# A change to a kernel

A Trainium2 kernel in raw Bass. Each change is traced through the code before it is run; then its result is given, and at the end why.

## The inputs

From the reference program:

~~~python
D_MODEL = 2048
BATCH = 1
SEQ = 128
DEPTH = 1
DEC_BATCH = 1
DEC_SEQ = 128
PAST_LEN = 128
GRID_W = 64
H_A = 8
DK_A = 128
DV_A = 128
CONV_K = 3
CHUNK = 64
H_B = 8
DQK_B = 64
DV_B = 2 * DQK_B
Q_BLOCK = 128
ROPE_BASE = 10000.0
N_GROUPS = 4
E_PER_GROUP = 8
N_EXPERTS = N_GROUPS * E_PER_GROUP
TOP_K = 2
D_FF_E = D_MODEL // 4
EPS = 1e-6
QKV_A = 2 * H_A * DK_A + H_A * DV_A
IN_SIZES = (QKV_A, H_A * DV_A, 2 * H_A, 2 * H_A, H_B * 2 * DQK_B, H_B * 2 * DQK_B, H_B * DV_B, 2 * D_MODEL)
N_IN = QKV_A + H_A * DV_A + 4 * H_A + 2 * H_B * 2 * DQK_B + H_B * DV_B + 2 * D_MODEL
F32 = jnp.float32
kernel_name = 'hybrid_deltanet_diffattn_hmoe_dit_step'
~~~

The reference program's inputs, by name, type and shape:

~~~text
x_prompt: float32 [1, 128, 2048]
x_sample: float32 [1, 128, 2048]
c: float32 [1, 2048]
state_delta: float32 [1, 1, 2, 8, 128, 128]
cache_k: float32 [1, 1, 8, 128, 128]
cache_v: float32 [1, 1, 8, 128, 128]
c_ctx: float32 [2048]
w_ada: float32 [1, 2048, 12288]
b_ada: float32 [1, 12288]
norm_mix: float32 [1, 2048]
norm_ffn: float32 [1, 2048]
w_in: float32 [1, 2048, 11296]
conv_a: float32 [1, 3, 3072]
a_log: float32 [1, 2, 8]
dt_bias: float32 [1, 2, 8]
onorm_a: float32 [1, 128]
lam: float32 [1, 4, 64]
subln_b: float32 [1, 128]
w_up_a: float32 [1, 1024, 2048]
w_up_b: float32 [1, 1024, 2048]
w_o: float32 [1, 2048, 2048]
w_rg: float32 [1, 2048, 4]
b_rg: float32 [1, 4]
w_re: float32 [1, 2048, 32]
b_re: float32 [1, 32]
w_e_gate: float32 [1, 32, 2048, 512]
w_e_up: float32 [1, 32, 2048, 512]
w_e_down: float32 [1, 32, 512, 2048]
norm_final: float32 [2048]
~~~

## The kernel

This version passes the check below. Parts that the changes do not touch are left out, as marked.

~~~python
from contextlib import ExitStack
import numpy as np
import concourse.bass as bass
from concourse import mybir
F32 = mybir.dt.float32
I32 = mybir.dt.int32
ALU = mybir.AluOpType
ACT = mybir.ActivationFunctionType
AX = mybir.AxisListType.X
P = 128
NP = 2
D = 2048
KT = D // P
H = 8
HD = H * P
GW = 64
NG, EG = 4, 8
NE = NG * EG
FF = 512
EPS = 1e-6
LAM_INIT = 0.2
SLOTS = 8
SW = 2048
CAP = 64
PAIRS = NE // 2
MAX_SLABS = NP * P // CAP
LEVELS = 7
QKV_A = 3 * HD
R_IN = 4
R_BG = R_IN + 7
BG_ADA = [3, 3, 4, 4, 2, 2, 5, 5]
R_GM = R_BG + 16
R_UPA, R_UPB, R_O, R_MOE = R_GM + 8, R_GM + 10, R_GM + 12, R_GM + 16
HW = SW // 2
UNITS = 96
C_ID, C_ONE, C_U, C_SU, C_IOTA, C_SEL, C_COS, C_SIN, C_TIE, C_THR, C_SEL2 = (
    0, 128, 256, 512, 640, 704, 960, 1024, 1088, 1096, 1099)
C_N = 1104
A_CONV, A_GATE, A_QB, A_OBT, A_OAT, A_TMP, A_N = 0, 6144, 8192, 14336, 16384, 18432, 24324
# ... lines 40 to 53 left out
    for half, pos in enumerate((i // GW, i % GW)):
# ... lines 55 to 61 left out
    lv = np.zeros((P, LEVELS, 2, P), np.float32)
# ... lines 63 to 69 left out
def program(nc, x_prompt, x_sample, c, state_delta, cache_k, cache_v, c_ctx, w_ada, b_ada, norm_mix, norm_ffn,
# ... lines 71 to 74 left out
    with ctx:
        sb = lambda name, *shape, dt=F32: ctx.enter_context(nc.sbuf_tensor(name, [P, *shape], dt))
        sem = lambda name: ctx.enter_context(nc.semaphore(name))
        ring = sb("ring", SLOTS, SW)
        hT = sb("hT", KT, NP * P)
        gate_rows = sb("gate_rows", 2, D)
        cst = sb("cst", C_N)
        arena = sb("arena", A_N)
        silu_cT = sb("silu_cT", KT, 32)
        cT = sb("cT", NP, KT)
        vecT = sb("vecT", P)
        cw = sb("cw", 3, 24)
# ... lines 87 to 90 left out
        alog = sb("alog", 16)
# ... lines 92 to 97 left out
        ba = sb("ba", NP, 32)
        sc = sb("sc", 2, 48)
        beta = sb("beta", NP, 16)
# ... lines 101 to 104 left out
        lam_t = sb("lam_t", 8)
# ... lines 106 to 109 left out
        ps = ctx.enter_context(nc.psum_tensor("ps", [P, 8, 512], F32))
        ident = cst[:, C_ID:C_ID + P]
        ones = cst[:, C_ONE:C_ONE + P]
        U = [cst[:, C_U + d * P:C_U + (d + 1) * P] for d in range(2)]
# ... lines 114 to 116 left out
        def ar(at, n):
            return arena[:, at:at + n]
        def heads(ap):
            return ap.rearrange("p (h d) -> p h d", d=P)
        def per_head(ap, n=P):
            return ap.unsqueeze(2).to_broadcast([P, ap.shape[1], n])
        def over_heads(ap, m=H):
            return ap.unsqueeze(1).to_broadcast([P, m, ap.shape[1]])
        def banks(a, n):
            return ps[:, a:a + n, :].rearrange("p b n -> p (b n)")
# ... lines 127 to 130 left out
        convT = ar(A_CONV, 6144).rearrange("p (m t) -> p m t", t=NP * P)
        gateS = ar(A_GATE, 2048).rearrange("p (a n) -> p a n", a=NP)
        qkvb = ar(A_QB, 6144).rearrange("p (s a n) -> p s a n", s=3, a=NP)
        obT = ar(A_OBT, 2048).rearrange("p (h t) -> p h t", t=NP * P)
        oaT = ar(A_OAT, 2048).rearrange("p (h t) -> p h t", t=NP * P)
        slot_full = [sem(f"slot_full{j}") for j in range(SLOTS)]
        slot_used = [sem(f"slot_used{j}") for j in range(SLOTS)]
        round_done = slot_used[SLOTS - 1]
# ... lines 139 to 149 left out
        xn_ready = sem("xn_ready")
        xn_turned = sem("xn_turned")
        hT_saved = sem("hT_saved")
        ba_done = sem("ba_done")
        ba_saved = sem("ba_saved")
        conv_mid = sem("conv_mid")
        in_saved = sem("in_saved")
        conv_done = sem("conv_done")
        dve_step = sem("dve_step")
        act_step = sem("act_step")
        kv_out = sem("kv_out")
        bag_exp = sem("bag_exp")
        bag_dve = sem("bag_dve")
        bag_ready = sem("bag_ready")
# ... lines 164 to 195 left out
        dl_M = sem("dl_M")
        dl_X = sem("dl_X")
        dl_Xs = sem("dl_Xs")
        dl_Y = sem("dl_Y")
        dl_T = sem("dl_T")
        dl_S0 = sem("dl_S0")
        dl_S0r = sem("dl_S0r")
        dl_R = sem("dl_R")
# ... lines 204 to 264 left out
        E_, Aqk, At, X_, T_, Tt = (heads(ar(A_QB + n * 1024, 1024)) for n in range(6))
        M_, V_, O_, K_ = (heads(ar(A_TMP + n * 1024, 1024)) for n in range(4))
        lvl = ar(A_TMP + 4096, LEVELS * 256).rearrange("p (n d i) -> p n d i", n=LEVELS, d=2)
# ... lines 268 to 288 left out
        def router(*shape):
            n = int(np.prod(shape))
            rt_at[0] += n
            t = rt[:, rt_at[0] - n:rt_at[0]]
            return t.rearrange("p (a b) -> p a b", a=shape[0]) if len(shape) > 1 else t
# ... lines 294 to 309 left out
        IN_COLS = [0, 1024, 2048, 3072, 4128, 5152, 6176]
        GM_COL = 7200
# ... lines 312 to 314 left out
            def load(j, r, dst, src):
                if r > 0:
                    sp.wait_ge(slot_used[j], r)
                sp.dma_start(dst, src).then_inc(slot_full[j], 16)
# ... lines 319 to 374 left out
        def _(pe):
            def full(j, r):
                pe.wait_ge(slot_full[j], 16 * (r + 1))
            def turn_norm(n):
                src = (xin, xn2)[n]
                for b in range(8):
                    for kk in range(2):
                        for p in range(NP):
                            last = pe.transpose(ps[:, b, (2 * kk + p) * P:(2 * kk + p + 1) * P],
                                                src[:, p, (2 * b + kk) * P:(2 * b + kk + 1) * P], ident)
                    last.then_inc(xn_turned, 1)
# ... lines 386 to 388 left out
            def turn_mod(s):
                pe.wait_ge(ada_saved, s + 1)
                for k in range(KT):
                    last = pe.matmul(ps[:, 4 * s, 2 * k:2 * k + 2], ada_rows[:, s, k * P:(k + 1) * P], sel2,
                                     start=True, stop=True)
                last.then_inc(mod_turned, 1)
            pe.wait_ge(silu_ready, 2)
            for s in range(2):
                if s == 1:
                    pe.wait_ge(vec_saved, 3)
                for q in range(4):
                    for j in range(4):
                        full((4 * q + j) % SLOTS, 2 * s + q // 2)
                    for n in range(4):
                        for j in range(4):
# ... lines 404 to 407 left out
                            if n == 3:
                                mm.then_inc(slot_used[k % SLOTS], 1)
                if s == 1:
                    turn_mod(0)
# ... lines 412 to 415 left out
            turn_norm(0)
            pe.wait_ge(hT_saved, 8)
            pe.wait_ge(small_in, 16 * 10)
            for p in range(NP):
                for k in range(KT):
                    mm = pe.matmul(ps[:, 7, 32 * p:32 * p + 32], hT[:, k, p * P:(p + 1) * P], w_ba[:, k, :],
                                   start=(k == 0), stop=(k == KT - 1))
            mm.then_inc(ba_done, 1)
            def in_group(n, r, turned):
                b0 = 4 * (n % 2)
                for j in range(SLOTS):
                    full(j, r)
                    w = ring[:, j, :].rearrange("p (k n) -> p k n", k=2)
                    for kk in range(2):
                        k = 2 * j + kk
                        if turned:
                            for m in range(8):
                                mm = pe.matmul(ps[:, b0 + m // 2, 256 * (m % 2):256 * (m % 2) + 256],
                                               w[:, kk, m * P:(m + 1) * P], hT[:, k, :],
                                               start=(k == 0 and m % 2 == 0), stop=(k == KT - 1),
                                               skip_group_check=True)
                        else:
                            for p in range(NP):
                                for h in range(2):
                                    mm = pe.matmul(ps[:, b0 + 2 * p + h, :], hT[:, k, p * P:(p + 1) * P],
                                                   w[:, kk, h * 512:(h + 1) * 512], start=(k == 0), stop=(k == KT - 1))
                    mm.then_inc(slot_used[j], 1)
                return mm
            for n in range(7):
                if n == 1:
                    pe.wait_ge(ba_saved, 1)
                if n >= 2:
                    pe.wait_ge(in_saved, n - 1)
                in_group(n, R_IN + n, n < 3)
            unit = [0]
            def stream(n):
                for u in range(unit[0], min(unit[0] + n, UNITS)):
                    grp, part = (u // 4, u % 4) if u < 32 else (8 + (u - 32) // 8, (u - 32) % 8)
                    b0 = 4 + 2 * (grp % 2)
                    if part == 0:
                        if grp == 0:
                            pe.wait_ge(in_saved, 6)
                        elif grp == 1:
                            pe.wait_ge(in_saved, 7)
                        else:
                            pe.wait_ge(bg_saved, grp - 1)
                        if 2 <= grp < 6:
                            pe.wait_ge(bg_kept, grp - 1)
                    if grp < 8:
                        for j in range(4):
                            full((4 * part + j) % SLOTS, R_BG + 2 * grp + part // 2)
                        for n2 in range(2):
                            for j in range(4):
                                k = 4 * part + j
                                mm = pe.matmul(ps[32 * j:32 * j + 32, b0 + n2, :], silu_cT[:, k, :],
                                               ring[:, k % SLOTS, n2 * 512:(n2 + 1) * 512], start=(part == 0),
                                               stop=(part == 3), tile_position=(0, 32 * j))
                                if n2 == 1:
                                    mm.then_inc(slot_used[k % SLOTS], 1)
                        if part == 2 and 1 <= grp < 5:
                            pe.wait_ge(bg_saved, grp)
                            for k in range(8):
                                mm = pe.matmul(ps[:, 4 + 2 * ((grp - 1) % 2), 2 * k:2 * k + 2],
                                               row_q[:, grp - 1, k * P:(k + 1) * P], sel2, start=True, stop=True)
                            mm.then_inc(bg_turned, 1)
                    else:
                        full(part, R_GM + grp - 8)
                        w = ring[:, part, 0:HW].rearrange("p (k n) -> p k n", k=2)
                        for kk in range(2):
                            for p in range(NP):
                                k = 2 * part + kk
                                mm = pe.matmul(ps[:, b0 + p, :], hT[:, k, p * P:(p + 1) * P], w[:, kk, :],
                                               start=(k == 0), stop=(k == KT - 1))
                        mm.then_inc(slot_used[part], 1)
                unit[0] += n
# ... lines 491 to 567 left out
            def each_head(bank, lhs, rhs):
                for h in range(H):
                    mm = pe.matmul(ps[:, bank + h // 4, (h % 4) * P:(h % 4 + 1) * P], lhs(h), rhs(h),
                                   start=True, stop=True)
                return mm
            for p in range(NP):
# ... lines 574 to 585 left out
                for d in range(2):
# ... lines 587 to 590 left out
                    for b in range(2):
                        mm = pe.matmul(ps[:, b, :], ones, At[:, 4 * b:4 * b + 4, :], start=True, stop=True)
                    mm.then_inc(dl_gcb, 1)
                    for b in range(2):
                        pe.matmul(ps[:, 2 + b, :], ones, Aqk[:, 4 * b:4 * b + 4, :], start=True, stop=True)
                    pe.wait_ge(dl_diff, n + 1)
                    each_head(0, kTh, kTh).then_inc(dl_gram, 1)
                    stream(1)
                    pe.wait_ge(dl_A, 2 * n + 1)
                    each_head(0, kTh, qTh).then_inc(dl_gram, 1)
                    if p == 1:
                        pe.wait_ge(dl_A, 2 * n + 1)
                        pe.wait_ge(s0_in, 16 * (d + 1))
                        each_head(2, kTh, lambda h: K_[:, h, :]).then_inc(dl_S0, 1)
                        pe.wait_ge(dl_A, 2 * n + 2)
                        each_head(0, qTh, lambda h: K_[:, h, :]).then_inc(dl_S0, 1)
                        stream(1)
                        pe.wait_ge(dl_S0r, 2 * d + 2)
                    else:
                        pe.wait_ge(dl_A, 2 * n + 2)
                    for lv in range(LEVELS):
                        pe.wait_ge(dl_M, LEVELS * n + lv + 1)
                        each_head(0, lambda h: M_[:, h, :], lambda h: ident if lv == 0 else T_[:, h, :]).then_inc(dl_X, 1)
                        if lv:
                            pe.wait_ge(dl_Xs, (LEVELS - 1) * n + lv)
                            if lv < LEVELS - 1:
                                each_head(2, lambda h: Tt[:, h, :], lambda h: X_[:, h, :])
                            each_head(0, lambda h: X_[:, h, :], lambda h: Tt[:, h, :]).then_inc(dl_Y, 1)
                        stream(1)
                    pe.wait_ge(dl_T, n + 1)
                    pe.wait_ge(dl_R, n + 1)
                    each_head(2, lambda h: Tt[:, h, :], lambda h: E_[:, h, :]).then_inc(dl_V, 1)
                    stream(1)
                    pe.wait_ge(dl_Vs, n + 1)
                    each_head(0, lambda h: Aqk[:, h, :], lambda h: M_[:, h, :]).then_inc(dl_O, 1)
                    if p == 0:
                        stream(1)
                        pe.wait_ge(dl_Vd, d + 1)
                        each_head(2, lambda h: K_[:, h, :], lambda h: X_[:, h, :]).then_inc(dl_S, 1)
                stream(2)
                pe.wait_ge(dl_on, p + 1)
# ... lines 632 to 634 left out
            def spread_gate(n, first, bank, done):
                for p in range(NP):
                    if first + p > 0:
                        pe.wait_ge(gt_saved, first + p)
                    for b in range(4):
                        last = pe.matmul(ps[:, bank + b, :], sel_row[p], gate_rows[:, n, b * 512:(b + 1) * 512],
                                         start=True, stop=True)
                    last.then_inc(done, 1)
                    stream(2)
# ... lines 644 to 712 left out
            def gather(half, t):
                if half == 0:
                    pe.wait_ge(mo_P, t)
                for k in range(8 * half, 8 * half + 8):
                    for p in range(NP):
                        mm = pe.matmul(ps[:, 3 + k // 4, (k % 4) * P:(k % 4 + 1) * P], h2[:, p, k * P:(k + 1) * P],
                                       onehot[:, p, :], start=(p == 0), stop=(p == 1))
                mm.then_inc(mo_gath, 1)
            def scatter(v):
                pe.wait_ge(mo_dns, v)
                pe.wait_ge(mo_PTs, v)
                for j in range(8):
                    if j >= 4:
                        pe.wait_ge(mo_ys, v * 8 + (j - 3))
                    pe.matmul(ps[:, 3 + j % 4, :], ohT[:, j // 4, :], oe[:, (j % 4) * 512:(j % 4 + 1) * 512],
                              start=True, stop=True).then_inc(mo_y, 1)
            def expand(part, v):
                for q in range(4):
                    for e in range(2):
                        pe.wait_ge(slot_full[2 * q + e], (v * 3 + (R_MOE - 3 + part + 1)) * 16)
                    for kk in range(4):
                        for e in range(2):
                            k = 4 * q + kk
                            mm = pe.matmul(ps[CAP * e:CAP * e + CAP, part, :], hg[:, k, CAP * e:CAP * e + CAP],
                                           ring[:, 2 * q + e, kk * 512:(kk + 1) * 512],
                                           start=(k == 0), stop=(k == KT - 1))
                            if kk == 3:
                                mm.then_inc(slot_used[2 * q + e], 1)
# ... lines 741 to 778 left out
        def _(dve):
            count = [0]
            def step(ins):
                ins.then_inc(dve_step, 1)
                count[0] += 1
                dve.wait_ge(dve_step, count[0])
            tt, ts, stt, red = dve.tensor_tensor, dve.tensor_scalar, dve.scalar_tensor_tensor, dve.tensor_reduce
            MUL, ADD, SUB, MAX, EQ = ALU.mult, ALU.add, ALU.subtract, ALU.max, ALU.is_equal
            roots = [0]
            def rsqrt_mean(ssq, out, n):
                w = ssq.shape[1]
                ts(ms[:, 0:w], ssq, 1.0 / n, EPS, MUL, ADD).then_inc(ms_ready, 1)
                roots[0] += 1
                dve.wait_ge(root_ready, roots[0])
                step(dve.reciprocal(out, rs[:, 0:w]))
# ... lines 794 to 808 left out
            def scaled_gain(n):
                gain = vecT[:, 96 + 16 * n:112 + 16 * n].unsqueeze(2).to_broadcast([P, KT, NP])
                step(stt(modA[:, n, :, :], mod[:, 3 * n + 1, :, :], 1.0, gain, ADD, MUL))
            scaled_gain(0)
            def modulate(n):
                for b in range(8):
                    out = hT[:, 2 * b:2 * b + 2, :].rearrange("p k (a t) -> p (k a) t", a=NP)
                    a = modA[:, n, 2 * b:2 * b + 2, :].rearrange("p k a -> p (k a)")
                    s = mod[:, 3 * n, 2 * b:2 * b + 2, :].rearrange("p k a -> p (k a)")
                    dve.wait_ge(xn_turned, 8 * n + b + 1)
                    step(tt(out, heads(ps[:, b, :]), per_head(a), MUL))
                    tt(out, out, per_head(s), ADD).then_inc(hT_saved, 1)
            modulate(0)
            dve.wait_ge(ba_done, 1)
            dve.tensor_copy(ba[:, :, :], ps[:, 7, 0:64].rearrange("p (a n) -> p a n", a=NP)).then_inc(ba_saved, 1)
            dve.wait_ge(ba_saved, 1)
            dve.wait_ge(small_in, 16 * 10)
# ... lines 826 to 832 left out
            step(red(lam_t[:, 1:2], lamv[:, 2, :], AX, ADD))
            step(ts(subln[:, :], subln[:, :], 1.0 - LAM_INIT, None, MUL))
            stt(sp_, al, -1.0, al, MUL, MAX).then_inc(bag_dve, 1)
            def conv(n):
                dve.wait_ge(conv_mid, n + 1)
                for m in range(8):
                    src = ps[:, 4 * (n % 2) + m // 2, 256 * (m % 2):256 * (m % 2) + 256].rearrange("p (a t) -> p a t", a=NP)
                    dst = convT[:, 8 * n + m, :].rearrange("p (a t) -> p a t", a=NP)
                    step(stt(dst[:, :, 1:P], src[:, :, 0:P - 1], cw[:, 0, 8 * n + m:8 * n + m + 1], dst[:, :, 1:P], MUL, ADD))
                    last = stt(dst[:, :, 0:P - 1], src[:, :, 1:P], cw[:, 2, 8 * n + m:8 * n + m + 1], dst[:, :, 0:P - 1], MUL, ADD)
                last.then_inc(in_saved, 1)
            for n in range(3):
                conv(n)
            dve.wait_ge(bag_exp, 1)
            step(ts(sc[:, :, 0:32], sc[:, :, 0:32], 1.0, None, ADD))
            step(tt(lam_t[:, 2:3], lam_t[:, 0:1], lam_t[:, 1:2], SUB))
            step(ts(lam_t[:, 2:3], lam_t[:, 2:3], LAM_INIT, None, ADD))
            dve.reciprocal(beta[:, :, :], sg_).then_inc(bag_dve, 1)
            dve.wait_ge(bag_exp, 2)
            step(stt(al, al, 0.0, sp_, MAX, ADD))
            step(stt(g[:, :, :], al, -1.0, over_heads(alog[:, :], NP), MUL, MUL))
            dve.tensor_copy(sc[:, 0, 32:33], g[:, 0, 0:1]).then_inc(bag_ready, 1)
            for p in range(NP):
                nk = 1 + p
                dve.wait_ge(in_saved, 7)
                if p == 1:
                    dve.wait_ge(at_pT, 1)
# ... lines 860 to 873 left out
                K = nk * P
# ... lines 875 to 878 left out
                for r in range(nk):
# ... lines 880 to 884 left out
                    tt(c5[:, :, hn * r:hn * (r + 1), :], scores, mx3.unsqueeze(3).to_broadcast([P, 2, hn, K]),
                       SUB).then_inc(at_cent, 1)
                dve.wait_ge(at_exp, p + 1)
                step(red(den[:, :], c4, AX, ADD))
                step(dve.reciprocal(den[:, :], den[:, :]))
                step(ts(den[:, 8:16], den[:, 8:16], lam_t[:, 2:3], None, MUL))
                step(tt(c4, c4, per_head(den[:, :], K), MUL))
                tt(c4[:, 0:8, :], c4[:, 0:8, :], c4[:, 8:16, :], SUB).then_inc(at_prob, 1)
                dve.wait_ge(at_o_saved, p + 1)
                step(tt(o_sq, o_b, o_b, MUL))
                step(red(mx[:, 0:8], heads(o_sq), AX, ADD))
                rsqrt_mean(mx[:, 0:8], den[:, 0:8], P)
                step(tt(heads(o_b), heads(o_b), per_head(den[:, 0:8]), MUL))
                tt(heads(o_b), heads(o_b), over_heads(subln[:, :]), MUL).then_inc(at_on, 1)
            dve.wait_ge(conv_done, 3)
            dve.wait_ge(at_scores, 3)
            dve.wait_ge(kv_out, 32)
            dve.wait_ge(at_oT, 2)
# ... lines 903 to 911 left out
            step(dve.tensor_copy(gc[:, :], ps[:, 0, 0:48]))
            tt(gc[:, 32:48], gc[:, 32:48], gc[:, 0:16], SUB).then_inc(gc_saved, 1)
            dve.wait_ge(gc_saved, 1)
            dve.wait_ge(gc_exp, 1)
            dve.wait_ge(lv_in, 16)
            for p in range(NP):
                for d in range(2):
# ... lines 919 to 935 left out
                    step(tt(At, heads(banks(0, 2)), E_, MUL))
                    tt(At, At, heads(banks(2, 2)), MUL).then_inc(dl_A, 1)
                    dve.wait_ge(dl_gram, 2 * n + 2)
                    tt(Aqk, heads(banks(0, 2)), E_, MUL).then_inc(dl_A, 1)
                    dve.wait_ge(dl_A, 2 * n + 2)
                    if p == 0:
                        dve.wait_ge(tok_saved, 1)
                        tt(E_, V_, per_head(beta[:, p, hd]), MUL).then_inc(dl_R, 1)
                    else:
                        egcp = per_head(egc[:, 16 + 8 * d:24 + 8 * d])
                        dve.wait_ge(tok_saved, 2)
                        dve.wait_ge(dl_S0, 2 * d + 1)
                        tt(E_, heads(banks(2, 2)), egcp, MUL).then_inc(dl_S0r, 1)
                        dve.wait_ge(dl_S0r, 2 * d + 1)
                        step(tt(E_, V_, E_, SUB))
                        tt(E_, E_, per_head(beta[:, p, hd]), MUL).then_inc(dl_R, 1)
                        dve.wait_ge(dl_S0, 2 * d + 2)
                        if d == 0:
                            tt(O_, heads(banks(0, 2)), egcp, MUL).then_inc(dl_S0r, 1)
                        else:
                            step(tt(M_, heads(banks(0, 2)), egcp, MUL))
                            tt(O_, O_, M_, ADD).then_inc(dl_S0r, 1)
                        dve.wait_ge(dl_S0r, 2 * d + 2)
                    if n in (1, 2):
                        dve.wait_ge(st_out, 16 * n)
                    for lv in range(LEVELS):
                        tt(M_, At, over_heads(lvl[:, lv, d, :]), MUL).then_inc(dl_M, 1)
                        dve.wait_ge(dl_X, LEVELS * n + lv + 1)
                        if lv == 0:
                            dve.wait_ge(dl_M, LEVELS * n + 1)
                            tt(T_, over_heads(ident), heads(banks(0, 2)), SUB)
                            step(tt(Tt, over_heads(ident), M_, SUB))
                        else:
                            dve.wait_ge(dl_Y, (LEVELS - 1) * n + lv)
                            if lv < LEVELS - 1:
                                tt(T_, T_, heads(banks(2, 2)), SUB)
                                step(tt(Tt, Tt, heads(banks(0, 2)), SUB))
                            else:
                                tt(Tt, Tt, heads(banks(0, 2)), SUB).then_inc(dl_T, 1)
                    if p == 0:
                        dve.wait_ge(dl_Vs, n + 1)
                        tt(X_, M_, per_head(egl[:, hd]), MUL).then_inc(dl_Vd, 1)
                    dve.wait_ge(dl_O, n + 1)
                    if n == 0:
# ... lines 980 to 987 left out
                step(tt(O_, O_, over_heads(onorm[:, :]), MUL))
                tt(O_, O_, heads(gateS[:, p, :]), MUL).then_inc(dl_on, 1)
                if p == 0:
                    dve.wait_ge(dl_oT, 1)
            def spread(n, first, bank, dst):
                for p in range(NP):
                    dve.wait_ge(gt_done, first + p + 1)
                    dve.wait_ge(gt_in, 16 * (first + 2))
                    tt(dst[:, p, :], dst[:, p, :], banks(bank, 4), ADD).then_inc(gt_saved, 1)
            spread(0, 0, 0, gt_b)
            dve.wait_ge(bg_kept, 4)
# ... lines 999 to 1038 left out
            def first_max(out, vals, top, t, n):
                step(red(top, vals, AX, MAX))
                step(tt(t, vals, per_head(top, n), EQ))
                step(tt(t, t, over_heads(cst[:, C_TIE:C_TIE + n], NP), MUL))
                step(red(r_tm, t, AX, MAX))
                step(tt(out, t, per_head(r_tm, n), EQ))
# ... lines 1045 to 1093 left out
            def one_hots(at, t):
                pos4 = r_pos[:, :, bass.ds(at, 2)].unsqueeze(3).to_broadcast([P, NP, 2, CAP])
                comb4 = r_comb[:, :, bass.ds(at, 2)].unsqueeze(3).to_broadcast([P, NP, 2, CAP])
                tt(oh4, iota4, pos4, EQ).then_inc(mo_oh, 1)
                dve.wait_ge(mo_oh, t)
                tt(ohc4, oh4, comb4, MUL).then_inc(mo_P, 1)
            def gathered_back(v):
                dve.wait_ge(mo_ys, v * 8)
                for j in range(8):
                    dve.wait_ge(mo_y, v * 8 + (j - 7))
                    tt(yacc_b[:, j, :], yacc_b[:, j, :], ps[:, 3 + j % 4, :], ADD).then_inc(mo_ys, 1)
# ... lines 1105 to 1135 left out
        def _(act):
            A = act.activation
            roots = [0]
            def root(w):
                roots[0] += 1
                act.wait_ge(ms_ready, roots[0])
                A(rs[:, 0:w], ms[:, 0:w], ACT.Sqrt).then_inc(root_ready, 1)
            def bcast(row):
                return row.partition_broadcast(P)
            act.dma_start(cst[:, :], consts).then_inc(boot_in, 16)
            for p, src in enumerate((c_ctx, c[0])):
                act.dma_start(cT[:, p, :], src.rearrange("(p k) -> p k", k=KT)).then_inc(boot_in, 16)
            act.dma_start(vec_rows[0:96, :], b_ada[0].rearrange("(r q) -> r q", q=P)).then_inc(boot_in, 16)
            act.dma_start(vec_rows[96:112, :], norm_mix[0].rearrange("(r q) -> r q", q=P)).then_inc(boot_in, 16)
# ... lines 1150 to 1156 left out
            for dst, src in ((alog[:, :], a_log[0].rearrange("a h -> (a h)")), (dtb[:, :], dt_bias[0].rearrange("a h -> (a h)")),
                             (lamv[:, :, :].rearrange("p a b -> p (a b)"), lam[0].rearrange("a h -> (a h)")),
                             (onorm[:, :], onorm_a[0]), (subln[:, :], subln_b[0]),
                             (b_rt[:, 0:NG], b_rg[0]), (b_rt[:, NG:], b_re[0])):
                act.dma_start(dst, bcast(src)).then_inc(small_in, 16)
            act.wait_ge(boot_in, 16 * 9)
            act.wait_ge(vec_saved, 1)
            for p in range(NP):
                A(silu_cT[:, :, p], cT[:, p, :], ACT.Silu).then_inc(silu_ready, 1)
            for p in range(NP):
                A(ar(8192 + 2048 * p, 2048), xin[:, p, :], ACT.Square, accum_out=mx[:, p:p + 1]).then_inc(ssq_ready, 1)
            root(2)
            for s in range(2):
                act.wait_ge(round_done, 2 * s + 2)
                A(ada_rows[:, s, :], banks(4 * s, 4), ACT.Copy).then_inc(ada_saved, 1)
            act.wait_ge(hT_saved, 8)
            act.dma_start(heads(cv), cache_v[0, 0].rearrange("h t d -> t h d")).then_inc(at_in, 16)
            act.wait_ge(vec_saved, 3)
            for n in range(3):
                act.wait_ge(round_done, R_IN + n + 1)
                for m in range(8):
                    last = A(convT[:, 8 * n + m, :], ps[:, 4 * (n % 2) + m // 2, 256 * (m % 2):256 * (m % 2) + 256],
                             ACT.Identity, scale=cw[:, 1, 8 * n + m:8 * n + m + 1])
                last.then_inc(conv_mid, 1)
                act.wait_ge(in_saved, n + 1)
                y = convT[:, 8 * n:8 * n + 8, :].rearrange("p m t -> p (m t)")
                A(y, y, ACT.Silu).then_inc(conv_done, 1)
            act.wait_ge(round_done, R_IN + 4)
            A(gateS.rearrange("p a n -> p (a n)"), banks(4, 4), ACT.Silu).then_inc(in_saved, 1)
            act.wait_ge(bag_dve, 1)
            A(sc[:, 0, 0:32].rearrange("p (a n) -> p a n", a=NP), ba[:, :, 0:16], ACT.Exp, scale=-1.0)
            A(sc[:, 1, 0:32], sc[:, 1, 0:32], ACT.Exp, scale=-1.0)
            A(alog[:, :], alog[:, :], ACT.Exp)
            A(lam_t[:, 0:2], lam_t[:, 0:2], ACT.Exp).then_inc(bag_exp, 1)
            act.wait_ge(bag_dve, 2)
            A(sc[:, 1, 0:32], sc[:, 1, 0:32], ACT.Ln).then_inc(bag_exp, 1)
            for n in range(4, 7):
                act.wait_ge(round_done, R_IN + n + 1)
                A(qkvb[:, n - 4, :, :].rearrange("p a n -> p (a n)"), banks(4 * (n % 2), 4), ACT.Copy).then_inc(in_saved, 1)
            act.wait_ge(in_saved, 7)
            act.dma_start(new_k[0, 0].rearrange("h t d -> t h d"), heads(qkvb[:, 1, 0, :])).then_inc(kv_out, 16)
            act.dma_start(new_v[0, 0].rearrange("h t d -> t h d"), heads(qkvb[:, 2, 0, :])).then_inc(kv_out, 16)
            unit = [0]
            def keep(n):
                for u in range(unit[0], min(unit[0] + n, UNITS)):
                    grp, part = (u // 4, u % 4) if u < 32 else (8 + (u - 32) // 8, (u - 32) % 8)
                    if grp < 8 and part == 2 and 1 <= grp < 5:
                        act.wait_ge(bg_turned, grp)
                        half = (grp - 1) % 2
                        A(mod[:, 3 + (grp - 1) // 2, 8 * half:8 * half + 8, :].rearrange("p k a -> p (k a)"),
                          ps[:, 4 + 2 * ((grp - 1) % 2), 0:16], ACT.Copy).then_inc(bg_kept, 1)
                    if grp < 8 and part == 3:
                        act.wait_ge(round_done, R_BG + 2 * grp + 2)
                        A(row_q[:, grp % 4, :], banks(4 + 2 * (grp % 2), 2), ACT.Copy).then_inc(bg_saved, 1)
                    elif grp >= 8 and part == 7:
                        act.wait_ge(round_done, R_GM + grp - 8 + 1)
                        A(ring[:, grp - 8, HW:SW], banks(4 + 2 * (grp % 2), 2), ACT.Copy).then_inc(bg_saved, 1)
                unit[0] += n
            keep(1)
            for p in range(NP):
                nk = 1 + p
                if p == 1:
                    act.wait_ge(at_on, 1)
                    act.dma_start(heads(ck), cache_k[0, 0].rearrange("h t d -> t h d")).then_inc(at_in, 16)
                t0 = 2 * p
                act.wait_ge(at_turned, t0 + 1)
                A(qT.rearrange("p h t -> p (h t)"), banks(0, 2), ACT.Copy).then_inc(at_saved, 1)
                act.wait_ge(at_turned, t0 + 2)
                A(kT.rearrange("p h t -> p (h t)"), banks(2, 2), ACT.Copy).then_inc(at_saved, 1)
# ... lines 1226 to 1285 left out
            def load_gate_bias(section, dst):
                for p in range(NP):
                    act.dma_start(dst[:, p, :], bcast(b_ada[0, section * D:(section + 1) * D])).then_inc(gt_in, 16)
# ... lines 1289 to 1313 left out
            def save_gathered(half, t):
                act.wait_ge(mo_gath, t * 2 + (half - 1))
                A(hg[:, 8 * half:8 * half + 8, :].rearrange("p k s -> p (k s)"), banks(3 + 2 * half, 2),
                  ACT.Copy).then_inc(mo_gaths, 1)
# ... lines 1318 to 1341 left out
_INS = ['x_prompt', 'x_sample', 'c', 'state_delta', 'cache_k', 'cache_v', 'c_ctx', 'w_ada', 'b_ada', 'norm_mix',
        'norm_ffn', 'w_in', 'conv_a', 'a_log', 'dt_bias', 'onorm_a', 'lam', 'subln_b', 'w_up_a', 'w_up_b', 'w_o',
        'w_rg', 'b_rg', 'w_re', 'b_re', 'w_e_gate', 'w_e_up', 'w_e_down', 'norm_final']
_OUTS = [(1, P, D), (1, P, D), (1, 1, 2, H, P, P), (1, 1, H, P, P), (1, 1, H, P, P)]
def kernel(**inputs):
# ... lines 1347 to 1352 left out
    for name, a in given.items():
        arrays[f"in_{name}_dram"] = a
        args.append(nc.dram_tensor(f"in_{name}_dram", a.shape, mybir.dt.from_np(a.dtype), kind="ExternalInput").ap())
    for i, shape in enumerate(_OUTS):
        args.append(nc.dram_tensor(f"out_{i}_dram", shape, F32, kind="ExternalOutput").ap())
# ... lines 1358 to 1361 left out
~~~

## The check

Each version is built for the chip and then run in the instruction-level simulator with its race detector on. The run must end, and the outputs must be finite and agree with the reference within bounds. A version can fail by a data race, a semaphore race, a deadlock, NaN or inf, wrong values, a read of memory that it has not written, or a refusal by the build. The simulator fills memory that was never written with NaN and refuses most reads of bytes that still belong to an earlier tile.

## Change 1, to the kernel above

~~~diff
--- before.py
+++ after.py
@@ -3,6 +3,7 @@
 import concourse.bass as bass
 from concourse import mybir
 F32 = mybir.dt.float32
+F32R = mybir.dt.float32r
 I32 = mybir.dt.int32
 ALU = mybir.AluOpType
 ACT = mybir.ActivationFunctionType
@@ -77,8 +78,14 @@
         sem = lambda name: ctx.enter_context(nc.semaphore(name))
         ring = sb("ring", SLOTS, SW)
         hT = sb("hT", KT, NP * P)
+        with nc.sbuf_tensor("w_hi", [P, 2, 1024], F32R) as w_hi, nc.sbuf_tensor("w_lo", [P, 2, 1024], F32R) as w_lo:
+            pass
         gate_rows = sb("gate_rows", 2, D)
         cst = sb("cst", C_N)
+        with nc.sbuf_tensor("arena_start", [P, A_OBT], F32), \
+                nc.sbuf_tensor("hT_hi", [P, KT, NP * P], F32R) as hT_hi, \
+                nc.sbuf_tensor("hT_lo", [P, KT, NP * P], F32R) as hT_lo:
+            pass
         arena = sb("arena", A_N)
         silu_cT = sb("silu_cT", KT, 32)
         cT = sb("cT", NP, KT)
@@ -150,6 +157,11 @@
         xn_ready = sem("xn_ready")
         xn_turned = sem("xn_turned")
         hT_saved = sem("hT_saved")
+        hi_x = sem("hi_x")
+        lo_x = sem("lo_x")
+        hi_w = sem("hi_w")
+        lo_w = sem("lo_w")
+        even_used = sem("even_used")
         ba_done = sem("ba_done")
         ba_saved = sem("ba_saved")
         conv_mid = sem("conv_mid")
@@ -421,32 +433,38 @@
                     mm = pe.matmul(ps[:, 7, 32 * p:32 * p + 32], hT[:, k, p * P:(p + 1) * P], w_ba[:, k, :],
                                    start=(k == 0), stop=(k == KT - 1))
             mm.then_inc(ba_done, 1)
-            def in_group(n, r, turned):
+            def in_group(n, turned):
                 b0 = 4 * (n % 2)
                 for j in range(SLOTS):
-                    full(j, r)
-                    w = ring[:, j, :].rearrange("p (k n) -> p k n", k=2)
                     for kk in range(2):
                         k = 2 * j + kk
-                        if turned:
-                            for m in range(8):
-                                mm = pe.matmul(ps[:, b0 + m // 2, 256 * (m % 2):256 * (m % 2) + 256],
-                                               w[:, kk, m * P:(m + 1) * P], hT[:, k, :],
-                                               start=(k == 0 and m % 2 == 0), stop=(k == KT - 1),
-                                               skip_group_check=True)
+                        if n == 0 and kk == 0:
+                            pe.wait_ge(lo_x, j + 1)
+                        pe.wait_ge(lo_w, KT * n + k + 1)
+                        terms = ((w_hi, hT_hi), (w_hi, hT_lo), (w_lo, hT_hi))
+                        for t, (w, x) in enumerate(terms):
+                            if turned:
+                                for m in range(8):
+                                    mm = pe.matmul(ps[:, b0 + m // 2, 256 * (m % 2):256 * (m % 2) + 256],
+                                                   w[:, kk, m * P:(m + 1) * P], x[:, k, :],
+                                                   start=(k == 0 and t == 0 and m % 2 == 0),
+                                                   stop=(k == KT - 1 and t == 2), skip_group_check=True)
+                            else:
+                                for p in range(NP):
+                                    for h in range(2):
+                                        mm = pe.matmul(ps[:, b0 + 2 * p + h, :], x[:, k, p * P:(p + 1) * P],
+                                                       w[:, kk, h * 512:(h + 1) * 512], start=(k == 0 and t == 0),
+                                                       stop=(k == KT - 1 and t == 2))
+                        if kk == 0:
+                            mm.then_inc(even_used, 1)
                         else:
-                            for p in range(NP):
-                                for h in range(2):
-                                    mm = pe.matmul(ps[:, b0 + 2 * p + h, :], hT[:, k, p * P:(p + 1) * P],
-                                                   w[:, kk, h * 512:(h + 1) * 512], start=(k == 0), stop=(k == KT - 1))
-                    mm.then_inc(slot_used[j], 1)
-                return mm
+                            mm.then_inc(slot_used[j], 1)
             for n in range(7):
                 if n == 1:
                     pe.wait_ge(ba_saved, 1)
                 if n >= 2:
                     pe.wait_ge(in_saved, n - 1)
-                in_group(n, R_IN + n, n < 3)
+                in_group(n, n < 3)
             unit = [0]
             def stream(n):
                 for u in range(unit[0], min(unit[0] + n, UNITS)):
@@ -833,25 +851,37 @@
             step(red(lam_t[:, 1:2], lamv[:, 2, :], AX, ADD))
             step(ts(subln[:, :], subln[:, :], 1.0 - LAM_INIT, None, MUL))
             stt(sp_, al, -1.0, al, MUL, MAX).then_inc(bag_dve, 1)
-            def conv(n):
-                dve.wait_ge(conv_mid, n + 1)
-                for m in range(8):
-                    src = ps[:, 4 * (n % 2) + m // 2, 256 * (m % 2):256 * (m % 2) + 256].rearrange("p (a t) -> p a t", a=NP)
-                    dst = convT[:, 8 * n + m, :].rearrange("p (a t) -> p a t", a=NP)
-                    step(stt(dst[:, :, 1:P], src[:, :, 0:P - 1], cw[:, 0, 8 * n + m:8 * n + m + 1], dst[:, :, 1:P], MUL, ADD))
-                    last = stt(dst[:, :, 0:P - 1], src[:, :, 1:P], cw[:, 2, 8 * n + m:8 * n + m + 1], dst[:, :, 0:P - 1], MUL, ADD)
-                last.then_inc(in_saved, 1)
-            for n in range(3):
-                conv(n)
-            dve.wait_ge(bag_exp, 1)
-            step(ts(sc[:, :, 0:32], sc[:, :, 0:32], 1.0, None, ADD))
-            step(tt(lam_t[:, 2:3], lam_t[:, 0:1], lam_t[:, 1:2], SUB))
-            step(ts(lam_t[:, 2:3], lam_t[:, 2:3], LAM_INIT, None, ADD))
-            dve.reciprocal(beta[:, :, :], sg_).then_inc(bag_dve, 1)
-            dve.wait_ge(bag_exp, 2)
-            step(stt(al, al, 0.0, sp_, MAX, ADD))
-            step(stt(g[:, :, :], al, -1.0, over_heads(alog[:, :], NP), MUL, MUL))
-            dve.tensor_copy(sc[:, 0, 32:33], g[:, 0, 0:1]).then_inc(bag_ready, 1)
+            def conv(n, m):
+                dve.wait_ge(conv_mid, 8 * n + m + 1)
+                src = ps[:, 4 * (n % 2) + m // 2, 256 * (m % 2):256 * (m % 2) + 256].rearrange("p (a t) -> p a t", a=NP)
+                dst = convT[:, 8 * n + m, :].rearrange("p (a t) -> p a t", a=NP)
+                step(stt(dst[:, :, 1:P], src[:, :, 0:P - 1], cw[:, 0, 8 * n + m:8 * n + m + 1], dst[:, :, 1:P], MUL, ADD))
+                last = stt(dst[:, :, 0:P - 1], src[:, :, 1:P], cw[:, 2, 8 * n + m:8 * n + m + 1], dst[:, :, 0:P - 1], MUL, ADD)
+                if m == 7:
+                    last.then_inc(in_saved, 1)
+            def bag():
+                dve.wait_ge(bag_exp, 1)
+                step(ts(sc[:, :, 0:32], sc[:, :, 0:32], 1.0, None, ADD))
+                step(tt(lam_t[:, 2:3], lam_t[:, 0:1], lam_t[:, 1:2], SUB))
+                step(ts(lam_t[:, 2:3], lam_t[:, 2:3], LAM_INIT, None, ADD))
+                dve.reciprocal(beta[:, :, :], sg_).then_inc(bag_dve, 1)
+                dve.wait_ge(bag_exp, 2)
+                step(stt(al, al, 0.0, sp_, MAX, ADD))
+                step(stt(g[:, :, :], al, -1.0, over_heads(alog[:, :], NP), MUL, MUL))
+                dve.tensor_copy(sc[:, 0, 32:33], g[:, 0, 0:1]).then_inc(bag_ready, 1)
+            for n in range(7):
+                for k in range(KT):
+                    j, kk = k // 2, k % 2
+                    if n == 0 and kk == 0:
+                        dve.wait_ge(hi_x, j + 1)
+                        tt(hT_lo[:, k:k + 2, :], hT[:, k:k + 2, :], hT_hi[:, k:k + 2, :].bitcast(F32), SUB).then_inc(lo_x, 1)
+                    dve.wait_ge(hi_w, KT * n + k + 1)
+                    tt(w_lo[:, kk, :], ring[:, j, kk * 1024:(kk + 1) * 1024], w_hi[:, kk, :].bitcast(F32),
+                       SUB).then_inc(lo_w, 1)
+                    if 1 <= n <= 3 and kk == 1:
+                        conv(n - 1, j)
+                if n == 4:
+                    bag()
             for p in range(NP):
                 nk = 1 + p
                 dve.wait_ge(in_saved, 7)
@@ -896,7 +926,7 @@
                 rsqrt_mean(mx[:, 0:8], den[:, 0:8], P)
                 step(tt(heads(o_b), heads(o_b), per_head(den[:, 0:8]), MUL))
                 tt(heads(o_b), heads(o_b), over_heads(subln[:, :]), MUL).then_inc(at_on, 1)
-            dve.wait_ge(conv_done, 3)
+            dve.wait_ge(conv_done, 6)
             dve.wait_ge(at_scores, 3)
             dve.wait_ge(kv_out, 32)
             dve.wait_ge(at_oT, 2)
@@ -1172,27 +1202,48 @@
             act.wait_ge(hT_saved, 8)
             act.dma_start(heads(cv), cache_v[0, 0].rearrange("h t d -> t h d")).then_inc(at_in, 16)
             act.wait_ge(vec_saved, 3)
-            for n in range(3):
-                act.wait_ge(round_done, R_IN + n + 1)
-                for m in range(8):
-                    last = A(convT[:, 8 * n + m, :], ps[:, 4 * (n % 2) + m // 2, 256 * (m % 2):256 * (m % 2) + 256],
-                             ACT.Identity, scale=cw[:, 1, 8 * n + m:8 * n + m + 1])
-                last.then_inc(conv_mid, 1)
-                act.wait_ge(in_saved, n + 1)
-                y = convT[:, 8 * n:8 * n + 8, :].rearrange("p m t -> p (m t)")
+            def tail(g, j):
+                if j == 0:
+                    act.wait_ge(round_done, R_IN + g + 1)
+                if g < 3:
+                    A(convT[:, 8 * g + j, :], ps[:, 4 * (g % 2) + j // 2, 256 * (j % 2):256 * (j % 2) + 256],
+                      ACT.Identity, scale=cw[:, 1, 8 * g + j:8 * g + j + 1]).then_inc(conv_mid, 1)
+                elif j % 2 == 0:
+                    b, cols = j // 2, slice(512 * (j // 2 % 2), 512 * (j // 2 % 2) + 512)
+                    dst = gateS[:, b // 2, cols] if g == 3 else qkvb[:, g - 4, b // 2, cols]
+                    ins = A(dst, ps[:, 4 * (g % 2) + b, :], ACT.Silu if g == 3 else ACT.Copy)
+                    if j == 6:
+                        ins.then_inc(in_saved, 1)
+            def conv_silu(g, half):
+                act.wait_ge(in_saved, g + 1)
+                y = convT[:, 8 * g + 4 * half:8 * g + 4 * half + 4, :].rearrange("p m t -> p (m t)")
                 A(y, y, ACT.Silu).then_inc(conv_done, 1)
-            act.wait_ge(round_done, R_IN + 4)
-            A(gateS.rearrange("p a n -> p (a n)"), banks(4, 4), ACT.Silu).then_inc(in_saved, 1)
-            act.wait_ge(bag_dve, 1)
-            A(sc[:, 0, 0:32].rearrange("p (a n) -> p a n", a=NP), ba[:, :, 0:16], ACT.Exp, scale=-1.0)
-            A(sc[:, 1, 0:32], sc[:, 1, 0:32], ACT.Exp, scale=-1.0)
-            A(alog[:, :], alog[:, :], ACT.Exp)
-            A(lam_t[:, 0:2], lam_t[:, 0:2], ACT.Exp).then_inc(bag_exp, 1)
-            act.wait_ge(bag_dve, 2)
-            A(sc[:, 1, 0:32], sc[:, 1, 0:32], ACT.Ln).then_inc(bag_exp, 1)
-            for n in range(4, 7):
-                act.wait_ge(round_done, R_IN + n + 1)
-                A(qkvb[:, n - 4, :, :].rearrange("p a n -> p (a n)"), banks(4 * (n % 2), 4), ACT.Copy).then_inc(in_saved, 1)
+            for n in range(7):
+                for k in range(KT):
+                    j, kk = k // 2, k % 2
+                    if n == 0 and kk == 0:
+                        act.wait_ge(hT_saved, j + 1)
+                        A(hT_hi[:, k:k + 2, :], hT[:, k:k + 2, :], ACT.Copy).then_inc(hi_x, 1)
+                    act.wait_ge(slot_full[j], 16 * (R_IN + n + 1))
+                    if kk == 0 and n + k > 0:
+                        act.wait_ge(even_used, 8 * n + j)
+                    elif kk == 1 and n + j > 0:
+                        act.wait_ge(slot_used[(j - 1) % SLOTS], R_IN + n + (1 if j else 0))
+                    A(w_hi[:, kk, :], ring[:, j, kk * 1024:(kk + 1) * 1024], ACT.Copy).then_inc(hi_w, 1)
+                    if n >= 1 and kk == 1:
+                        tail(n - 1, j)
+                    if 2 <= n <= 4 and k in (2, 4):
+                        conv_silu(n - 2, k // 2 - 1)
+                if n == 4:
+                    act.wait_ge(bag_dve, 1)
+                    A(sc[:, 0, 0:32].rearrange("p (a n) -> p a n", a=NP), ba[:, :, 0:16], ACT.Exp, scale=-1.0)
+                    A(sc[:, 1, 0:32], sc[:, 1, 0:32], ACT.Exp, scale=-1.0)
+                    A(alog[:, :], alog[:, :], ACT.Exp)
+                    A(lam_t[:, 0:2], lam_t[:, 0:2], ACT.Exp).then_inc(bag_exp, 1)
+                    act.wait_ge(bag_dve, 2)
+                    A(sc[:, 1, 0:32], sc[:, 1, 0:32], ACT.Ln).then_inc(bag_exp, 1)
+            for j in range(8):
+                tail(6, j)
             act.wait_ge(in_saved, 7)
             act.dma_start(new_k[0, 0].rearrange("h t d -> t h d"), heads(qkvb[:, 1, 0, :])).then_inc(kv_out, 16)
             act.dma_start(new_v[0, 0].rearrange("h t d -> t h d"), heads(qkvb[:, 2, 0, :])).then_inc(kv_out, 16)
~~~

### Trace

1. Hunks in order.
- `F32R` is added.
- `w_hi`, `w_lo` (2x1024 words each) are allocated and released before `gate_rows`.
- `hT_hi`, `hT_lo` (4096 words each) are allocated and released after an `arena_start` of A_OBT words.
- Semaphores `hi_x`, `lo_x`, `hi_w`, `lo_w`, `even_used` are added.
- PE `in_group` uses three float32r products per k, waits on `lo_x`/`lo_w`, and increments `even_used` and `slot_used[j]`.
- DVE makes the low parts. `conv` goes per m and is interleaved, and `bag()` runs at the end of n=4.
- The DVE `conv_done` wait goes from 3 to 6.
- ACT makes the high parts, with `tail` and `conv_silu` interleaved. `conv_mid` rises once per m, `conv_done` twice per group.

2. Space. w_hi and w_lo take 8192 B each, together the 16384 B of `gate_rows`. After `cst`, 14336 + 4096 + 4096 = 22528 words are below A_N = 24324. The peak does not grow. hT_hi covers arena words 14336..18432 (obT, oaT) and hT_lo covers 18432..22528 (the first 4096 words of TMP).

3. Do the overlays meet live data? convT, gateS and qkvb end at 14336, so the saves of the groups miss hT_hi. `lvl` begins at 18432+4096 = 22528, just past hT_lo. The Square scratch is 8192..12288. Wherever xin lies, its turns end before `xn_turned` 8, hence before ACT passes `act.wait_ge(hT_saved, 8)`. `ada_rows`, if it shares `gate_rows`, is read by `turn_mod`, whose results `modulate(0)` needs, so it is also finished. The views for `cv`, `row_q` and the attention scratch are left out. `cv` is loaded while hT_hi and hT_lo live, and its address cannot be checked. That stays an open risk. Attention on DVE and ACT starts after `in_saved` 7, past the last product.

4. ACT to DVE to PE, n=0. For k=0 ACT writes hT_hi[0:2] and increments `hi_x` to 1. It waits `slot_full[0]` 16*5, writes w_hi[0], and `hi_w` becomes 1. DVE waits `hi_x` 1, subtracts into hT_lo, waits `hi_w` 1, and writes w_lo[0]. PE waits `lo_x` 1 and `lo_w` 1. Every new operand is written before its read. PE does not wait on hi_x or hi_w itself, but DVE's increments follow them. DVE's reads of hT follow `hi_x`, which follows `hT_saved`, so its own earlier writes are complete.

5. Is w_hi[0] overwritten early? For k=2, n=0, the wait is `even_used` 1, incremented by the last matmul of k=0. At n=3, j=5 it is 29 = 24+5, the use at j=4. At n=6, j=7 it is 55. For odd k at n=0, j=1 the wait is `slot_used[0]` 5, where round 4 has just ended. At n=3, j=0 it is `slot_used[7]` 7, where round 6 has ended. At n=6, j=7 it is `slot_used[6]` 11. Matmuls complete in program order, as the Trainium skill's TensorE page says, so the last increment covers all three terms. DVE writes w_lo only after this `hi_w`, and DVE's older read of w_hi lies before the `lo_w` that PE awaited. Both halves are protected.

6. Is the ring slot released too soon? ACT and DVE now read it. PE increments `slot_used[j]` after `lo_w` for the odd k, and that lies behind both halves' reads by both engines. SP's `sp.wait_ge(slot_used[j], r)` is enough. The dropped PE `full(j, r)` is replaced by ACT's `slot_full` wait with the same value.

7. PSUM accumulation. For turned groups, start is at k=0, t=0 and even m only. Odd m finds cleared bits and overwrites, and t=1,2 accumulate. For plain groups start occurs once per bank. hi*hi + hi*lo + lo*hi leaves out only lo*lo, a tiny term. Both operands are float32r, written as float32r by ACT and DVE. The subtraction reads the rounded hi through `bitcast(F32)`, so the residual matches it. Each output fits in a bank.

8. Banks between groups. PE enters n=2 after `in_saved` 1, which comes from conv(0,7) at DVE n=1, k=15. That needs `conv_mid` 8 from ACT's `tail(0, 7)` at n=1, k=15, which in turn needs only PE progress in group 1. PE enters n=5 after `in_saved` 4, from tail(3,6) at n=4, k=13. No cycle. Group 1 needs bank 7 free, and the `ba_saved` wait remains.

9. Could in_saved's increments from two engines swap? The third is DVE's conv(2,7). ACT's fourth, at n=4, k=13, follows `conv_silu(2, 0)` at k=2, which waits `in_saved` 3. Ordered. Numbers 5, 6 and 7 are ACT alone.

10. conv and SiLU. `conv_mid` value 8n+m+1 matches one increment per tail. conv_silu(g,half) covers m 4half..4half+3 after `in_saved` g+1, hence after all DVE writes of that group. It fires at n=2,3,4 for k=2 and 4, giving 6 increments, the new count. If an unseen wait on `conv_done` still says 3, it could only be weaker; ACT's queue has all six before its attention work.

11. Same bank from two engines: conv(0,0) on DVE reads bank 0 and ACT's tail(0,1) reads bank 0 too. Ordered? tail(0,1) comes after ACT's k=3 copy, which waits `slot_used[0]`, i.e. PE's k=1. That needs only DVE's `lo_w` for k=1, issued before conv(0,0). So no semaphore orders the pair; the first such edge is at k=4 through `even_used`. Both are reads, so no bytes can be spoiled by address, but the PSUM page says two engines reading one bank and quadrant at once collide. In time, DVE's two short instructions of about 254 elements run behind `lo_w` k=1. ACT must meanwhile wait for 24 matmuls of 256 columns (about 2.6 us warm) and then copy 1024 elements (about 1 us). An overlap in time is therefore unlikely. A check that takes reads against reads without regard to time would object.

12. DVE and PE on one bank: conv(n-1) reads the other half of PSUM from group n's writes. tail(g,j) for g>=3 reads bank 4*(g%2)+j/2 into row b//2, column half b%2, matching `b0 + 2 * p + h`. tail(6,·) runs after the loop and waits round_done 11.

13. Gate values: DVE's `bag_dve` 1 comes before the loop. At the end of n=4 ACT gives `bag_exp` 1, DVE answers `bag_dve` 2, and ACT gives `bag_exp` 2. Both engines reach this with all of n=4 issued, and PE can finish n=4 unaided. No hang. After `in_saved` 7, `stream` keeps its old guards. ACT's writes to `gate_rows` follow round_done 11, so w_hi and w_lo are dead.

14. Weighing. No write-read conflict or cycle is found. The riskiest new access is ACT's overwrite of w_hi, closed by `act.wait_ge(even_used, 8 * n + j)` and its odd counterpart. The remaining risks are the unordered read pair of step 11 and the unseen address of `cv`. The forecast is that the version passes.

Verdict before the run: it passes the check (chance of passing: 73 in 100).

### Result

The version failed with a data race.

~~~text
PsumBankConflict: PSUM bank conflict (core 0): Activation READ(ps) and the earlier DVE READ(ps) both use PSUM bank 0, partitions 0-31, and nothing orders them: the earlier instruction is DVE instruction #63 and engine Activation is only synchronized with DVE instructions through #61.
Prior Instruction I-5941 : DVE TensorScalarPtr wait:S[dve_step]>=17 out=[dt.float32@arena_set:[[24324, 128], [128, 2], [1, 127]]] in=[dt.float32@ps_set+1:[[4096, 128], [128, 2], [1, 127]], dt.float32@cw_set+48:[[72, 128], [1, 1]], dt.float32@arena_set:[[24324, 128], [128, 2], [1, 127]]] op0=AluOpType.mult reverse0=False op1=AluOpType.add reverse1=False apply_transpose=False is_tensor_scalar_addr=False is_scalar_tensor_tensor=True is_tensor_tensor_scan=False negate_second_output=False 
Current Instruction I-7098 : ACT Activation out=[dt.float32@arena_set+256:[[24324, 128], [1, 256]]] in=[dt.float32@ps_set+256:[[4096, 128], [1, 256]], 0, dt.float32@cw_set+25:[[72, 128], [1, 1]], 0] func=ActivationFunctionType.Identity  update:S[conv_mid]++1
~~~

## Trying a fix

Step 11 found this pair. The DVE instruction with `ps_set+1` and `cw_set+48` is the second `stt` of `conv(0, 0)`. The Activation with `ps_set+256` and `cw_set+25` is `tail(0, 1)`, synchronized through #61, not #63. Even-numbered blocks in all three convolution groups repeat it.

~~~diff
--- before.py
+++ after.py
@@ -853,5 +853,5 @@
             stt(sp_, al, -1.0, al, MUL, MAX).then_inc(bag_dve, 1)
             def conv(n, m):
-                dve.wait_ge(conv_mid, 8 * n + m + 1)
+                dve.wait_ge(conv_mid, 8 * n + m // 2 * 2 + 2)
                 src = ps[:, 4 * (n % 2) + m // 2, 256 * (m % 2):256 * (m % 2) + 256].rearrange("p (a t) -> p a t", a=NP)
                 dst = convT[:, 8 * n + m, :].rearrange("p (a t) -> p a t", a=NP)
@@ -879,5 +879,6 @@
                     tt(w_lo[:, kk, :], ring[:, j, kk * 1024:(kk + 1) * 1024], w_hi[:, kk, :].bitcast(F32),
                        SUB).then_inc(lo_w, 1)
-                    if 1 <= n <= 3 and kk == 1:
+                    if 1 <= n <= 3 and k % 4 == 3:
+                        conv(n - 1, j - 1)
                         conv(n - 1, j)
                 if n == 4:
~~~

DVE now reads a bank only after both ACT tails on it, and the next tail uses another bank. At k=3, 7, 11 and 15 DVE issues `lo_w` before it waits, and the awaited `tail` directly follows the `hi_w` copy already consumed, so no cycle appears. `conv(n, 7)` still raises `in_saved` at k=15, with unchanged counts. Later values, the hidden attention views and other accesses that the first fault hid remain the risk. Chance of passing: 82 in 100.

The patched version passed the check.

The run confirms that the pair is ordered and that no cycle or second fault appears in the simulator; the patched version was not run on a chip. The patch cures the fault: DVE takes each bank after both ACT reads of it. It gives up DVE's start on the even block while ACT still waits to read the odd one. The two hunks were tested only together. For g >= 3 ACT alone reads the banks, so those tails need no mending.

## Why change 1 failed

The PSUM page of the Trainium skill decides the case: two engines on one bank and quadrant need ordering, ScalarE-read with VectorE-read included. Before the change, `last.then_inc(conv_mid, 1)` released DVE only after all eight ACT reads of a group.

On a chip, a real overlap raises `PSUM_COLLISION` and can corrupt reads. Whether this timing ever overlaps is not run; PE's 24 intervening matmuls make it unlikely.

The trace in hindsight. Step 11 already held the failure, then let estimated durations decide: "An overlap in time is therefore unlikely." The detector judges ordering edges, not estimated time.

Step 14 carried the unordered read pair forward as a remaining risk and still forecast a pass. The printed lines sufficed: `.then_inc(conv_mid, 1)` on each block releases DVE after half a bank. The recounted semaphore values in steps 5, 8, 9 and 10 hold.

To carry over. When a per-group signal is split so that ScalarE and VectorE alternate over PSUM, check that any two accesses by different engines to one bank and quadrant are ordered; waiting for the whole bank is one way to order them. Expect the check to refuse an unordered pair there, reads against reads included, whatever the estimated timing.
